# A change to a kernel

A Trainium2 kernel in raw Bass. Each change is traced through the code before it is run; then its result is given, and at the end why.

## The inputs

From the reference program:

~~~python
D_MODEL = 1024
BATCH = 1
SEQ = 256
DEPTH = 2
CTX_LEN = 256
GRID_W = 64
N_MIXERS = 4
Q_BLOCK = 128
ROPE_THETA = 10000.0
NORM_EPS = 1e-6
N_MOD = 9
D_FF = 2816
NEG_INF = -1e30
DA_QK_DIM = 64
DA_HEADS = D_MODEL // (2 * DA_QK_DIM)
DA_V_DIM = 2 * DA_QK_DIM
DA_QKV = 2 * DA_HEADS * 2 * DA_QK_DIM + DA_HEADS * DA_V_DIM
GA_HEAD_DIM = 128
GA_HEADS = D_MODEL // GA_HEAD_DIM
GA_KV_HEADS = 2
MLA_HEADS = 16
MLA_Q_RANK = 256
MLA_KV_RANK = 128
MLA_NOPE_DIM = 64
MLA_ROPE_DIM = 32
MLA_V_DIM = 64
SWA_HEAD_DIM = 64
SWA_HEADS = D_MODEL // SWA_HEAD_DIM
SWA_KV_HEADS = 2
WINDOW = 128
BAND = Q_BLOCK + 2 * WINDOW
DEPTH_2 = 1
HEAD_DIM = 64
DSA_GROUPS = ((128, 1), (512, 4), (2048, 16))
DSA_HEADS_PER_GROUP = 4
DSA_HEADS = DSA_HEADS_PER_GROUP * len(DSA_GROUPS)
MOBA_HEADS = 8
MOBA_BLOCK = 256
MOBA_TOPK = 3
MOBA_Q_CHUNK = 64
D_FF_2 = ((8 * D_MODEL // 3 + 127) // 128) * 128
DSA_WIDTH = DSA_HEADS * HEAD_DIM
MOBA_WIDTH = MOBA_HEADS * HEAD_DIM
EPS = 1e-6
NEG = -1e30
def setup_inputs(seed=0):
    out = dict(first_inputs(seed))
    for name, value in second_inputs(seed + 1).items():
        if name != "x":
            out[name + "_2"] = value
    return out
def setup_inputs(seed=0):
    import zlib
    import numpy as np
    out = dict(_drawn_inputs(seed))
    spreads = {}
    factors = {'da_subln': 4.321,
     'ga_q_norm': 8.0,
     'ga_k_norm': 8.0,
     'norm_ffn1_2': 8.0,
     'norm_mix_2': 8.0,
     'norm_ffn2_2': 23.447,
     'norm_final_2': 8.123}
    for name, (base, spread) in spreads.items():
        noise = np.random.default_rng([zlib.crc32(name.encode()), seed]).standard_normal(out[name].shape)
        drawn = base * np.exp(spread * noise) if base else spread * noise
        out[name] = __import__('jax').numpy.asarray(drawn.astype(out[name].dtype))
    for name, factor in factors.items():
        out[name] = (out[name] * factor).astype(out[name].dtype)
    return out
~~~

## The kernel

This version passes the check below. Parts that the changes do not touch are left out, as marked.

~~~python
import numpy as np
import concourse.bass as bass
import concourse.mybir as mybir
D = 1024
CH = D // 128
CTX, SEQ = 256, 256
TOK = CTX + SEQ
FULL, LAT = slice(0, TOK), slice(CTX, TOK)
DFF = 2816
FCH = DFF // 128
EPS = 1e-6
MASKED = -1e30
GRID_W = 64
THETA = 10000.0
RING = 6
# ... lines 16 to 18 left out
FULL_U = slice(0, 256)
TW = 1024
DA_HEADS, DA_QK = 8, 64
GA_HEADS, GA_KV, GA_DIM = 8, 2, 128
# ... lines 23 to 27 left out
ADA_SLOTS = 4
ADA_FIRST = 2 * CH
# ... lines 30 to 44 left out
def sub_blocks():
# ... lines 46 to 48 left out
    ada, at = {}, ADA_FIRST
# ... lines 50 to 57 left out
    for n, (kind, tok_in, tok_out, layer, part) in enumerate(spec):
# ... lines 59 to 75 left out
    for b in out:
        if b["kind"] == "ffn":
            cols[b["t_out"]:b["t_out"] + 3 * CH] = [128 * (k1 - k0) for k0, k1 in out_parts("ffn")] * CH
        elif b["kind"] == "b2":
            cols[b["t_body"] + 32:b["t_out"]:3] = [6 * 128] * CH
    return out, cols
def out_pieces(kind, tok):
    if tok == LAT:
        return [(j, LAT, {"ffn": 4 + j % 2, "b2": j % 2, "ga": (0, 1, 4, 5)[j % 4]}[kind]) for j in range(CH)]
    if kind == "ffn":
        tail = [(j, half) for half in halves(FULL) for j in range(6, CH)]
        return [(j, FULL, 4 + j % 2) for j in range(6)] + [(j, half, (4, 5, 0, 1)[i]) for i, (j, half) in enumerate(tail)]
    return [(2, LAT, 4), (3, LAT, 5), (0, FULL, 0), (1, FULL, 1)] + [(j, LAT, 4 + j % 2) for j in range(4, CH)] \
# ... lines 89 to 97 stand in the diff
    def item(what, s, g, tok, **more):
        nonlocal t, idx
        it = {"what": what, "s": s, "g": g, "tok": tok, "t": t, "idx": idx, "norm": False, "rope": False, **more}
        t, idx = t + 1, idx + 1
        return it
    if kind == "da":
        for h in range(DA_HEADS):
            items = [item("q", h, 0, FULL, rope=True, par=h % 3), item("k", h, 0, FULL, rope=True, par=h % 3),
                     item("v", h, 0, FULL, par=h % 3)]
            tiles = (2, 0, 3, 1) if h < DA_HEADS - 1 else (2, 3, 0, 1)
            sets.append({"s": h, "items": items, "q": items[:1], "k": items[1:2], "v": items[2:],
                         "units": [{"qt": qt, "keys": TOK if qt >= 2 else CTX, "ocol": qt * 128} for qt in tiles]})
    elif kind == "ga":
# ... lines 111 to 119 stand in the diff
            sets.append({"s": h, "items": items, "q": items[:1], "k": [made["k", g]], "v": [made["v", g]],
                         "units": [{"qt": qt, "keys": TOK, "ocol": qt * 128} for qt in (2, 3)]})
    else:
        for s in range(6):
            ng = 3 if s < 2 else 1
            items = [item(w, s, g, LAT, par=s % 2) for g in range(ng) for w in "qkv"]
            sets.append({"s": s, "items": items, "q": items[0::3], "k": items[1::3], "v": items[2::3],
                         "units": [{"qt": qt, "j": j, "keys": 128 * (qt + 1), "ocol": (2 * j + qt) * 128}
                                   for j in (0, 1) for qt in (1, 0)]})
    for st in sets:
        st["first_unit"] = U
        for u in st["units"]:
            u.update(U=U, set=st, tiles=u["keys"] // 128)
            U += 1
        st["last_unit"] = U - 1
        if kind == "da" and st["s"] == DA_HEADS - 1:
            st["outs"] = [{"s": st["s"], "tok": LAT, "after": U - 3}, {"s": st["s"], "tok": slice(0, CTX), "after": U - 1}]
        else:
# ... lines 138 to 145 stand in the diff
        nonlocal turns, ropes, norms, heads
        entry = [op, x, None]
        if op in ("ss", "rot", "vtr", "T", "oss"):
            entry[2] = turns
            turns += 1
        if op == "rot":
# ... lines 152 to 156 left out
        if op in ("ss", "vtr", "oss"):
            x["turn"] = entry[2]
# ... lines 159 to 170 left out
        u["blocks"] = [(g, kt) for g in range(len(u["set"]["v"])) for kt in range(u["tiles"])]
# ... lines 172 to 176 left out
    def add_part(part):
# ... lines 178 to 180 left out
        it, _, k1 = part
# ... lines 182 to 184 left out
    def prepare(n):
        op, it, _ = pending.pop(n)
        add(op, it)
        if op == "ss":
            pending.append(("rot", it, clock + 2))
        if op == "oss":
            normed_heads.append(it)
            if it["s"] == DA_HEADS - 1:
                after_scores()
                after_combination()
    def prepare_due():
        for n, (_, _, due) in enumerate(pending):
            if due <= clock:
                prepare(n)
                return
    def prepare_all(of):
        while True:
            n = next((n for n, (_, it, _) in enumerate(pending) if any(it is o for o in of)), None)
            if n is None:
                return
            prepare(n)
    def parts(s):
        if s >= len(sets):
# ... lines 208 to 220 stand in the diff
    for part in lead:
        begun.add(part[0]["idx"])
        add_part(part)
        prepare_due()
    units = [u for st in sets for u in st["units"]]
    if kind == "b2":
        filler = [(n, k, k + 2, 0) for n in range(2) for k in range(0, CH, 2)]
    else:
        last = sets[-1]["s"]
        filler = [(d, k, min(k + 2, last), min(k + 2, last)) for k in range(0, last, 2) for d in range(2)]
    def fill(count):
        nonlocal clock
        while count and filler and filler[0][3] <= done:
# ... lines 234 to 237 left out
    for U in range(len(units) + LAG):
        done = heads
# ... lines 240 to 291 left out
    done = len(sets)
# ... lines 293 to 295 left out
def build(nc, A):
    F32, F32R = mybir.dt.float32, mybir.dt.float32r
    ACT, ALU, AX = mybir.ActivationFunctionType, mybir.AluOpType, mybir.AxisListType
    BLOCKS, COLS = sub_blocks()
# ... lines 300 to 308 left out
    def region(start):
        at = [start]
        def take(name, shape, dt=F32):
            t = nc.alloc_sbuf_tensor_at(name, [128, *shape], dt, offset=at[0])
            at[0] += (int(np.prod(shape)) * 4 + 31) // 32 * 32
            return t
        return take, at
    take, _ = region(H0)
    h = take("h", [CH, TOK])
    take, _ = region(U0)
    u_hi, u_lo = take("u_hi", [CH, TOK], F32R), take("u_lo", [CH, TOK], F32R)
    take, _ = region(U0)
    y = take("y", [CH, TOK])
    take, _ = region(U0)
    final = take("final", [CH, SEQ])
    take, _ = region(GU0)
    gu_hi, gu_lo = take("gu_hi", [FCH, TOK], F32R), take("gu_lo", [FCH, TOK], F32R)
    take, _ = region(GU0 + 4 * TOK * 4)
    first_a = take("first_a", [7, D])
    take, _ = region(GU0 + FCH * TOK * 4)
    first_b = take("first_b", [9, D])
    take, _ = region(U0)
    sq_first = take("sq_first", [CH, TOK])
    take, _ = region(U0 + CH * TOK * 4)
    lam_t = take("lam_t", [2, DA_QK])
    take, _ = region(GU0 + (FCH - ADA_FREE) * TOK * 4)
    ada_hi = take("ada_hi", [2, D])
    take, _ = region(GU0 + (2 * FCH - ADA_FREE) * TOK * 4)
    ada_lo = take("ada_lo", [2, D])
    take, _ = region(U0 + CH * TOK * 4)
    ada_out = take("ada_out", [ADA_SLOTS, D])
    take, _ = region(GU0)
    v1 = take("v1", [4, TOK])
    take, at = region(GU0)
    q_st, k_st = take("q_st", [1536]), take("k_st", [1536])
    vT = take("vT", [768])
    v_st = take("v_st", [1536])
    prob = take("prob", [2, 1024])
    pcomb = take("pcomb", [2, 768])
    probT = take("probT", [2, 768])
    rope_a, rope_b = take("rope_a", [SEQ]), take("rope_b", [SEQ])
# ... lines 350 to 356 stand in the diff
    mg_hi, mg_lo = take("mg_hi", [CH, SEQ], F32R), take("mg_lo", [CH, SEQ], F32R)
    dist = take("dist", [NDIST])
    sbias = take("sbias", [2, 768])
    assert at[0] <= RING0
    take, _ = region(MIX0 - (2 * SEQ + 2 * 768 + 2 * 768 + 2048) * 4)
    sig_a, sig_b, mg = take("sig_a", [2, SEQ]), take("sig_b", [2, SEQ]), take("mg", [2, SEQ])
    take, _ = region(RING0)
    w_raw, w_hi = take("w_raw", [RING, TW]), take("w_hi", [RING, TW], F32R)
    take, _ = region(RING0)
    w_lo = take("w_lo", [RING, TW], F32R)
    take, at = region(MISC0)
# ... lines 368 to 371 left out
    ones = take("ones", [128])
    rstd = take("rstd", [TOK])
    sqsum = rstd
    sq = take("sq", [2, TOK])
    s_up = sq
    ada_sum = take("ada_sum", [2, 2])
    silu_c, silu_t = take("silu_c", [2, D]), take("silu_t", [CH, 2])
    stat = take("stat", [4, 8])
    small = take("small", [16])
# ... lines 381 to 387 stand in the diff
    eps = small[:, 0:1]
    neg_lam = small[:, 1:2]
    sem = nc.alloc_semaphore
    raw_landed = [sem(f"raw_landed{i}") for i in range(RING)]
    ada_landed = [sem(f"ada_landed{i}") for i in range(ADA_SLOTS)]
    hi_ready, lo_ready, tile_used = sem("hi_ready"), sem("lo_ready"), sem("tile_used")
# ... lines 394 to 414 left out
    for kind in ("da", "ga", "b2"):
# ... lines 416 to 427 left out
    def width(tok):
        return tok.stop - tok.start
# ... lines 430 to 447 left out
        (_, m), = conds({**b, "tok": LAT})
# ... lines 449 to 453 left out
        (_, m), = conds(b)
# ... lines 455 to 466 left out
    def full_chunks(idx):
        return range(2 * (idx - 3), 2 * (idx - 2)) if 3 <= idx < 7 else ()
    def bank_before(b, i):
        return max((k for k in range(i) if b["pieces"][k][2] == b["pieces"][i][2]), default=None)
    def piece_end(b, i):
        j, tok, _ = b["pieces"][i]
        if b["split"] and tok == LAT:
            splits = [x for x in BLOCKS if x["split"] and x["n"] < b["n"]]
            return lat_done, sum(len(tail_of(x, LAT)) for x in splits) + tail_of(b, LAT).index(i) + 1
        parts = len(out_parts(b["kind"]))
        return tile_used, b["t_out"] + parts * (j + 1)
    LATE = {"ffn": {"m": 0, "v3": 1}, "da": {"r1": 0, "r4": 1, "m": 2, "v0": 3, "v2": 4, "v4": 5}}
    def late_piece(b, point):
        n = LATE[b["kind"]].get(point) if b["split"] else None
        return None if n is None else tail_of(b, halves(FULL)[1])[n]
# ... lines 482 to 489 stand in the diff
        return it["par"] * room + it.get("place", it["g"]) * SEQ
    def item_stage(it):
        n = width(it["tok"])
        if it["what"] == "v":
            off = it["g"] * SEQ
            return vT[:, off:off + n]
        off = place_of(it)
        return (q_st if it["what"] == "q" else k_st)[:, off:off + n]
    def latents(it):
        off = place_of(it) + width(it["tok"]) - SEQ
        return (q_st if it["what"] == "q" else k_st)[:, off:off + SEQ]
# ... lines 501 to 503 left out
    def scores_of(kind, u):
        b0 = 4 + 2 * (u["U"] % 2)
        if kind == "da":
# ... lines 507 to 509 left out
    def pv_bank(kind, s, tok=LAT):
# ... lines 511 to 527 left out
    def _(sp):
# ... lines 529 to 532 left out
        def load_ada(phase, n, slot):
            if n >= ADA_FIRST + ADA_SLOTS:
                sp.wait_ge(m_done, n - ADA_SLOTS + 1)
            sp.dma_start(ada_tile(phase, slot), A["ada_w"][n]).then_inc(ada_landed[slot], 16)
        def load(src, t):
            if t >= RING:
                sp.wait_ge(tile_used, t - RING + 1)
            sp.dma_start(w_raw[:, t % RING, 0:COLS[t]], src).then_inc(raw_landed[t % RING], 16)
# ... lines 541 to 552 left out
        for b in BLOCKS:
            t0 = b["t_body"]
            if b["kind"] == "ffn":
                first, body_steps, out_tiles = b["ada"]
# ... lines 557 to 559 left out
                if body_steps and t0:
                    sp.wait_ge(tile_used, t0)
# ... lines 562 to 567 left out
                for j in range(CH):
# ... lines 569 to 571 left out
                    if out_tiles and j < len(ADA_OUT):
                        sp.wait_ge(tile_used, b["t_out"])
                        sp.wait_ge(m_done, first)
                        for x in range(sum(ADA_OUT[:j]), sum(ADA_OUT[:j + 1])):
                            load_ada("output", first + x, x % ADA_SLOTS)
            elif b["kind"] == "b2":
                load_whole(A["b2_qkv"], t0, 0, RING)
                sp.wait_ge(tile_used, t0)
# ... lines 580 to 594 left out
    def _(pool):
        def rest(t):
            slot, cols = t % RING, COLS[t]
# ... lines 598 to 608 left out
    def _(act):
        logs = [0]
        scalar = nc.scalar
        def head(t):
            slot, cols = t % RING, COLS[t]
            act.wait_ge(raw_landed[slot], 16 * (t // RING + 1))
            scalar.activation(w_hi[:, slot, 0:cols], w_raw[:, slot, 0:cols], ACT.Copy).then_inc(hi_ready, 1)
        def tile_done(t):
            act.wait_ge(tile_used, t + 1)
        made = [0]
# ... lines 619 to 638 left out
        for c in range(CH):
            if c % 4 == 0:
                act.wait_ge(h_in[c // 4], 16)
            scalar.activation(sq_first[:, c, :], h[:, c, :], ACT.Square).then_inc(first_sq, 1)
        def square(nb, p, tok, c):
# ... lines 644 to 646 left out
            scalar.activation(sq_of(c, tok), h[:, c, tok], ACT.Square).then_inc(hsq_ready, 1)
# ... lines 648 to 687 left out
        def piece_square(b, i):
# ... lines 689 to 692 left out
            scalar.activation(sq[:, i % 2, tok], psum[:, bank, tok], ACT.Square).then_inc(ysq_ready, 1)
        def transition(b, nb):
            t0 = nb["t_body"] if nb["n"] < len(BLOCKS) else N_TILES
            def at(point):
# ... lines 697 to 744 left out
        def output(b):
            parts, pieces = out_parts(b["kind"]), b["pieces"]
# ... lines 747 to 768 left out
            for i, (j, tok, _) in enumerate(pieces):
                for p in range(len(parts)):
                    t = b["t_out"] + len(parts) * j + p
                    tile_done(t)
                    if b["layer"] is not None and p == len(parts) - 1:
                        piece_square(b, i)
                    refill(t)
                if b["layer"] is None:
                    if nb.get("raw"):
                        u_high(nb, 0, LAT, j)
                    square(nb, 0, LAT, j)
        def mixer(b):
            kind = b["kind"]
            S = MS[kind]
# ... lines 783 to 789 stand in the diff
                    refill(x["t"])
                    for c in full_chunks(x["idx"]):
                        act.wait_ge(full_v, c + 1)
                        scalar.activation(u_hi[:, c, FULL_U], h[:, c % 4, FULL_U], ACT.Copy).then_inc(full_hi, 1)
# ... lines 794 to 807 stand in the diff
                refill(x["t"])
            for op, x, turn in order:
                if op == "first":
                    for it in x:
                        evacuate(it)
                elif op == "proj":
                    if x[2] == CH:
                        evacuate(x[0])
                elif op == "ss":
                    act.wait_ge(S["turn_ready"], turn + 1)
# ... lines 818 to 821 left out
                elif op == "S":
# ... lines 823 to 827 left out
                    for m in range(2 if kind == "da" else 1):
                        if kind == "da":
                            src = scores_of(kind, x)[:, m, :]
                        else:
                            src = scores_of(kind, x) if kind == "ga" else sbias[:, U % 2, 0:n]
# ... lines 833 to 835 left out
                elif op == "T":
                    u, a, e = x
                    act.wait_ge(S["turn_ready"], turn + 1)
                    scalar.activation(probT[:, u["U"] % 2, a * 128:e * 128], psum[:, TURN[turn % 2], 0:(e - a) * 128],
                                      ACT.Copy).then_inc(turn_freed(S, turn)[0], 1)
                    if kind == "da" and u["set"]["s"] == DA_HEADS - 1:
                        heads_to(min(b["t_out"] + 4 + u["U"] - u["set"]["first_unit"], b["t_out"] + RING - 1))
                elif op == "O":
                    act.wait_ge(S["pv_ready"], x["after"] + 1)
                    s, tok = x["s"], x["tok"]
                    if kind == "da":
                        if last_oss is not None:
                            act.wait_ge(S["turn_ready"], last_oss + 1)
                        if tok == FULL:
                            last_oss = x["turn"]
                        scalar.activation(o_sq[:, tok], psum[:, pv_bank(kind, s, tok), tok], ACT.Square).then_inc(S["osq_ready"], 1)
                    elif kind == "ga":
                        scalar.activation(o_hi[:, s, LAT], psum[:, pv_bank(kind, s), LAT], ACT.Copy).then_inc(S["ohi_ready"], 1)
# ... lines 854 to 858 left out
                elif op == "oss":
                    act.wait_ge(S["turn_ready"], turn + 1)
# ... lines 861 to 866 left out
        def gates(b):
            scalar.preload_act_table_set(SIG_SET)
            t0 = b["t_body"] + 30
            for j in range(CH):
                for n, sig in ((0, sig_a), (1, sig_b)):
                    tile_done(t0 + 3 * j + n)
                    scalar.activation(sig[:, j % 2, :], psum[:, 4 * (j % 2) + n, 0:SEQ], ACT.Sigmoid).then_inc(sig_ready, 1)
# ... lines 874 to 888 left out
    def _(dve):
# ... lines 890 to 893 left out
        vec.memset(ones[:, :], 1.0).then_inc(set_up, 1)
# ... lines 895 to 908 left out
        def dot(tile, c, q, junk, out, behind=1):
            dve.wait_ge(ada_dot, q - behind + ADA0)
# ... lines 911 to 927 left out
        def ada_tile_in(n, slot):
            dve.wait_ge(ada_landed[slot], 16 * (1 + (n - ADA_FIRST) // ADA_SLOTS))
# ... lines 930 to 950 left out
        def hacc(nb, p, tok, c):
            if c == 0:
                return
            done = (CH - 1) * (nb["np"] + p) + c - 1
            dve.wait_ge(hsq_ready, CH * (nb["np"] + p) + c + 1)
            if c > 1:
                dve.wait_ge(hacc_ready, done)
# ... lines 958 to 963 left out
        def v_part(nb, p, tok, c, r=None):
# ... lines 965 to 988 left out
        def piece(b, i):
# ... lines 990 to 992 left out
            if b["split"] or i + 1 < len(b["pieces"]):
                if b["ac"] + i:
                    dve.wait_ge(yacc_ready, b["ac"] + i)
                vec.tensor_tensor(sqsum[:, tok], sqsum[:, tok], sq[:, i % 2, tok], ALU.add).then_inc(yacc_ready, 1)
# ... lines 997 to 1000 left out
        def transition(b, nb):
            def at(point):
# ... lines 1003 to 1064 left out
        def ffn_body(b):
            tok, f = b["tok"], b["f"]
            n0, first, _ = b["ada"]
            for m in range(FCH):
                j = m % 2
                if m < 2 * first:
                    for x in range(2):
                        slot = (2 * m + x) % ADA_SLOTS
# ... lines 1073 to 1076 left out
                if b["raw"]:
                    if m == 0:
                        dve.wait_ge(rstd_h_ready, b["np"] + 1)
                    dve.wait_ge(tile_used, b["t_body"] + 2 * m + 1)
# ... lines 1081 to 1085 left out
                    dve.wait_ge(tile_used, b["t_body"] + 2 * m + 2)
# ... lines 1087 to 1092 left out
                dve.wait_ge(tile_used, b["t_body"] + 2 * m + 2)
# ... lines 1094 to 1139 left out
        def mixer(b):
            kind = b["kind"]
            S = MS[kind]
            order, _, n_first = plans[kind]
# ... lines 1144 to 1148 left out
            def combine(u):
# ... lines 1150 to 1155 left out
                if U >= 2:
                    dve.wait_ge(S["turn_ready"], t_turn[U - 2] + 1)
                out = pcomb[:, U % 2, 0:n]
                if kind != "da":
                    vec.tensor_scalar(out, prob[:, U % 2, 0:n], stat[:, U % 4, 6:7], None, ALU.mult).then_inc(S["pc_ready"], 1)
                    return
                vec.tensor_tensor(stat[:, U % 4, 7:8], stat[:, U % 4, 7:8], neg_lam, ALU.mult)
                vec.tensor_scalar(prob[:, U % 2, 0:n], prob[:, U % 2, 0:n], stat[:, U % 4, 6:7], None, ALU.mult)\
                   .then_inc(S["comb_part"], 1)
                dve.wait_ge(S["comb_part"], U + 1)
                vec.scalar_tensor_tensor(out=out, in0=prob[:, U % 2, 512:512 + n], scalar=stat[:, U % 4, 7:8],
# ... lines 1167 to 1173 stand in the diff
                for c in full_chunks(it["idx"]):
                    if c >= 4:
                        dve.wait_ge(full_lo, c - 3)
                    vec.scalar_tensor_tensor(out=h[:, c % 4, FULL_U], in0=h[:, c, LAT], scalar=raw_gain(b, c), in1=rstd[:, LAT],
                                             op0=ALU.mult, op1=ALU.mult).then_inc(full_v, 1)
                    if c % 2:
# ... lines 1180 to 1190 left out
            for op, x, turn in order:
# ... lines 1192 to 1202 left out
                    vec.scalar_tensor_tensor(out=item_stage(x), in0=item_stage(x), scalar=gain, in1=rs[:, x["tok"]],
                                             op0=ALU.mult, op1=ALU.mult).then_inc(S["normed"], 1)
                elif op == "rot":
                    if x["norm"]:
                        dve.wait_ge(S["normed"], x["norm_n"])
                    dve.wait_ge(S["turn_ready"], turn + 1)
# ... lines 1209 to 1211 left out
                    vec.tensor_tensor(rope_b[:, :], psum[:, TURN[turn % 2], 0:SEQ], sin, ALU.mult).then_inc(turn_freed(S, turn)[0], 1)
                    dve.wait_ge(*turn_freed(S, turn))
                    vec.tensor_tensor(latents(x), rope_a[:, :], rope_b[:, :], ALU.add).then_inc(S["qk_ready"], 1)
                elif op == "vtr":
                    dve.wait_ge(S["turn_ready"], turn + 1)
                    n = width(x["tok"])
                    vec.tensor_copy(v_st[:, place_of(x):place_of(x) + n], psum[:, TURN[turn % 2], 0:n])\
                       .then_inc(turn_freed(S, turn)[0], 1)
                elif op == "C":
                    combine(x)
                elif op == "S":
# ... lines 1223 to 1225 left out
                    if kind == "b2":
# ... lines 1227 to 1237 left out
                        src = sbias[:, U % 2, 0:ng * n]
                    else:
                        src = scores_of(kind, x)
                    vec.tensor_reduce(stat[:, U % 4, 0:maps], src, AX.X, ALU.max, negate=True).then_inc(S["max_part"], 1)
# ... lines 1242 to 1277 left out
        def gates(b):
            t0 = b["t_body"] + 30
            for j in range(CH):
                bank = 4 * (j % 2)
                dve.wait_ge(sig_ready, 2 * j + 2)
                dve.wait_ge(tile_used, t0 + 3 * j + 3)
# ... lines 1284 to 1308 left out
    def _(pe):
        mm = nc.tensor.matmul
        pe.wait_ge(set_up, 2)
        def blocks(slot, out, moving, ks, first=0, start=True, stop=True, ready=None, rest_ready=None):
            for n, k in enumerate(ks):
                if ready is not None:
                    ready(k)
                w = slice((first + n) * 128, (first + n + 1) * 128)
                x_hi, x_lo = moving(k)
                mm(out, w_hi[:, slot, w], x_hi, start=start and n == 0, stop=False)
                mm(out, w_lo[:, slot, w], x_hi, start=False, stop=False)
                if rest_ready is not None:
                    rest_ready(k)
                last = mm(out, w_hi[:, slot, w], x_lo, start=False, stop=stop and n == len(ks) - 1)
            return last
        def split(t):
            pe.wait_ge(lo_ready, t + 1)
            return t % RING
        def y_sum(b, p):
# ... lines 1328 to 1332 left out
            if b["split"]:
                mm(psum[:, SUMS, tok], ones[:, :], sqsum[:, tok], start=True, stop=True).then_inc(yss_ready, 1)
# ... lines 1335 to 1337 left out
            mm(psum[:, SUMS, tok], ones[:, :], sq[:, last % 2, tok], start=False, stop=True).then_inc(yss_ready, 1)
        def last_norm(b, p):
            return BLOCKS[b["n"] + 1]["np"] + p
        def h_sum(nb, p, tok=None):
            tok = tok or halves(FULL)[p]
            if two_halves(nb):
                pe.wait_ge(hacc_ready, (CH - 1) * (nb["np"] + p + 1))
                mm(psum[:, SUMS, tok], ones[:, :], sq_of(CH - 1, tok), start=True, stop=True).then_inc(hss_ready, 1)
                return
            pe.wait_ge(hacc_ready, (CH - 1) * (nb["np"] + p + 1) - 1)
            mm(psum[:, SUMS, tok], ones[:, :], sq_of(CH - 2, tok), start=True, stop=False)
            pe.wait_ge(hsq_ready, CH * (nb["np"] + p + 1))
            mm(psum[:, SUMS, tok], ones[:, :], sq_of(CH - 1, tok), start=False, stop=True).then_inc(hss_ready, 1)
        def normed(tok):
            return lambda k: (u_hi[:, k, tok], u_lo[:, k, tok])
        def keep_clock(bank, count=8):
            for _ in range(count):
                mm(psum[:, bank, 0:128], ones[:, :], ones[:, :], start=True, stop=True)
# ... lines 1356 to 1358 left out
        def first_phase(b, tiles, extra=()):
            before = BLOCKS[b["n"] - 1] if b["n"] else None
            split = before is not None and before["split"]
            parts = halves(b["tok"])
            waited = set()
            def run(p, t, bank, ks):
                if p == 0 and t not in waited:
                    waited.add(t)
                    pe.wait_ge(lo_ready, t + 1)
# ... lines 1368 to 1381 stand in the diff
                        for t, bank, _ in tiles[a:e]:
                            last = run(0, t, bank, [k])
                            if k == CH - 1:
                                last.then_inc(tile_used, 1)
                    if a == 0:
                        h_sum(b, 0, LAT)
                return
            for a, e in ((0, 2), (2, 4)):
                if a and split:
                    pe.wait_ge(y_evac, before["pc"] + len(before["pieces"]) - 2)
                for k in range(2):
                    for t, bank, _ in tiles[a:e]:
                        run(0, t, bank, [k])
                if split and a == 0 and before["kind"] == "ffn":
                    y_sum(before, 1)
            for k in range(2, CH):
                if split and before["kind"] == "da" and k == 4:
                    y_sum(before, 1)
# ... lines 1400 to 1426 stand in the diff
            mm(psum[:, SUMS, :], ones[:, :], sq_first[:, CH - 1, :], start=True, stop=True).then_inc(first_sum, 1)
            def shift(c):
                pe.wait_ge(shift_in[c], 16)
                if c == 0:
                    pe.wait_ge(first_rstd, 1)
                if c >= 2:
                    pe.wait_ge(shift_ready, c - 1)
                for k in range(CH):
                    last = mm(psum[:, SUMS + c % 2, 0:2], first_tile(CH + c)[:, k * 128:(k + 1) * 128], silu_t[:, k, :],
                              start=k == 0, stop=k == CH - 1)
                last.then_inc(shift_sum, 1)
            def run(t, bank, tok, k):
                if k == 0:
                    pe.wait_ge(lo_ready, t + 1)
                last = blocks(t % RING, psum[:, bank, tok], normed(tok), [k], first=k, start=k == 0, stop=k == CH - 1,
                              **u_chunk(b, 1))
                if k == CH - 1:
                    last.then_inc(tile_used, 1)
# ... lines 1445 to 1457 left out
        def ffn_body(b):
            tok, t0 = b["tok"], b["t_body"]
            tiles = [(t0 + n, pair_bank(n // 2) + n % 2, tok) for n in range(6)]
# ... lines 1461 to 1471 left out
            for m in range(3 if tok == FULL and b["n"] else 2, FCH):
                pe.wait_ge(g_ready, FCH * b["f"] + m)
                for n in range(2):
                    wide = columns_of(b, tok)
                    blocks(split(t0 + 2 * m + n), psum[:, pair_bank(m) + n, wide], normed(wide), range(CH)).then_inc(tile_used, 1)
            pe.wait_ge(g_ready, FCH * b["f"] + 20 + PAIR0)
        def output(b):
            n = b["n"]
            parts = out_parts(b["kind"])
            if b["kind"] == "ffn":
                ready = lambda k: pe.wait_ge(gu_ready, FCH * b["f"] + k + 1 + PAIR0)
                moving = lambda tok: lambda k: (gu_hi[:, k, tok], gu_lo[:, k, tok])
            elif b["kind"] == "b2":
                ready = lambda k: pe.wait_ge(merged_ready, max(k, CH - 2) + 1 + PAIR0)
                moving = lambda tok: lambda k: (mg_hi[:, k, :], mg_lo[:, k, :])
            else:
                ready = lambda k: pe.wait_ge(MS[b["kind"]]["olo_ready"], k + 1)
                if b["kind"] == "da":
                    ctx_ready = lambda k: pe.wait_ge(MS["da"]["olo_ready"], k + 2)
                moving = lambda tok: lambda k: (o_hi[:, k, tok], o_lo[:, k, tok])
# ... lines 1492 to 1494 left out
            for i, (j, tok, bank) in enumerate(b["pieces"]):
# ... lines 1496 to 1502 left out
                for p, (k0, k1) in enumerate(parts):
                    t = b["t_out"] + len(parts) * j + p
                    ends = p == len(parts) - 1
# ... lines 1506 to 1508 left out
                    else:
                        slot, at = split(t), k0
                        for hook, run in ((y_hook, lambda: y_sum(b, 0)), (h_hook, lambda: h_sum(BLOCKS[n + 1], 0))):
                            if hook and i in late and hook[0] == late.index(i) and k0 < hook[1] < k1:
                                blocks(slot, psum[:, bank, tok], moving(tok), range(at, hook[1]), first=at - k0,
                                       start=at == 0, stop=False)
                                at = hook[1]
                                run()
                        if b["kind"] == "da" and i == 0:
                            blocks(slot, psum[:, bank, tok], moving(tok), range(0, 4), stop=False, ready=ready)
                            at = 4
# ... lines 1520 to 1522 left out
                    if not (b["split"] and tok == LAT):
                        last.then_inc(tile_used, 1)
                    elif ends:
                        last.then_inc(lat_done, 1)
        def mixer(b):
            kind = b["kind"]
            S = MS[kind]
            order, n_items, n_first = plans[kind]
# ... lines 1531 to 1533 left out
            def item_ready(it):
                if it["rope"]:
                    pe.wait_ge(S["qk_ready"], it["rope_n"])
                else:
                    pe.wait_ge(S["proj_evac"], it["idx"] + 1)
            def turn_wait(turn):
                if turn == 0:
                    pe.wait_ge(S["proj_evac"], 2)
                if turn >= 2:
# ... lines 1543 to 1552 stand in the diff
                    if b["raw"] and x["idx"] >= RAW_ITEMS:
                        moving = normed(FULL_U)
# ... lines 1555 to 1568 stand in the diff
                        pe.wait_ge(S["normed"], x["norm_n"])
                    else:
                        pe.wait_ge(S["proj_evac"], x["idx"] + 1)
                    turn_wait(turn)
                    mm(psum[:, TURN[turn % 2], 0:SEQ], rot, latents(x), start=True, stop=True).then_inc(S["turn_ready"], 1)
                elif op == "vtr":
                    pe.wait_ge(S["proj_evac"], x["idx"] + 1)
                    turn_wait(turn)
                    src = item_stage(x)
                    for kt in range(width(x["tok"]) // 128):
                        last = nc.tensor.transpose(psum[:, TURN[turn % 2], kt * 128:(kt + 1) * 128],
                                                   src[:, kt * 128:(kt + 1) * 128], ident)
                    last.then_inc(S["turn_ready"], 1)
                elif op == "S":
                    U, st, n = x["U"], x["set"], x["keys"]
                    if U == 0:
                        pe.wait_ge(S["proj_evac"], n_first)
# ... lines 1586 to 1596 left out
                    if kind == "ga":
                        q = latents(st["q"][0])[:, x["qt"] * 128 - CTX:x["qt"] * 128 - CTX + 128]
                        k0 = place_of(st["k"][0])
                        last = mm(out, q, k_st[:, k0:k0 + n], start=True, stop=True)
                    elif kind == "da":
                        for m in range(2):
                            rows = slice(64 * m, 64 * m + 64)
                            q0, k0 = place_of(st["q"][0]) + x["qt"] * 128, place_of(st["k"][0])
                            last = mm(out[:, m, :], q_st[rows, q0:q0 + 128], k_st[rows, k0:k0 + n], start=True, stop=True)
                    else:
                        rows = slice(64 * x["j"], 64 * x["j"] + 64)
                        for g in range(len(st["v"])):
                            q0, k0 = place_of(st["q"][g]) + x["qt"] * 128, place_of(st["k"][g])
# ... lines 1610 to 1612 left out
                elif op == "T":
                    u, a, e = x
                    pe.wait_ge(S["pc_ready"], u["U"] + 1)
                    turn_wait(turn)
# ... lines 1617 to 1619 left out
                    last.then_inc(S["turn_ready"], 1)
                elif op == "PV":
                    st, U = x["set"], x["U"]
                    done = x["turns"] + [it["turn"] for it in st["v"]]
                    for bank in range(2):
                        if any(n % 2 == bank for n in done):
                            pe.wait_ge(*turn_freed(S, max(n for n in done if n % 2 == bank)))
# ... lines 1627 to 1640 left out
                elif op == "early":
                    d, k0, k1 = x
                    if d + k0 == 0:
                        pe.wait_ge(S["proj_evac"], n_items)
                    if kind == "b2":
# ... lines 1646 to 1648 left out
                        if k1 == CH:
                            last.then_inc(tile_used, 1)
                    else:
                        t = b["t_out"] + d
                        pe.wait_ge(S["olo_ready"], k1)
# ... lines 1654 to 1660 left out
        def oss(entry):
            _, x, turn = entry
            S, tok = MS["da"], x["tok"]
            pe.wait_ge(S["osq_ready"], x["n"] + 1)
            pe.wait_ge(*turn_freed(S, turn - 2))
            mm(psum[:, TURN[turn % 2], tok], ones[:, :], o_sq[:, tok], start=True, stop=True).then_inc(S["turn_ready"], 1)
        def gates(b):
            t0 = b["t_body"] + 30
            branch = lambda k: (y_hi[:, k, :], y_lo[:, k, :])
            def chunk(j, early=False):
                bank = 4 * (j % 2)
                if not early:
                    pe.wait_ge(merged_ready, j + 1)
                    for n in range(2):
                        t = t0 + 3 * j + n
                        blocks(split(t), psum[:, bank + n, 0:SEQ], normed(FULL_U), range(CH)).then_inc(tile_used, 1)
                slot = split(t0 + 3 * j + 2)
                if early:
                    pe.wait_ge(MS["b2"]["olo_ready"], 6)
                blocks(slot, psum[:, bank + 2, 0:SEQ], branch, range(0, 2))
                blocks(slot, psum[:, bank + 3, 0:SEQ], branch, range(2, 6), first=2).then_inc(tile_used, 1)
# ... lines 1682 to 1705 left out
def _tables():
# ... lines 1707 to 1712 left out
    def rope(dim):
# ... lines 1714 to 1727 left out
    parts = []
# ... lines 1729 to 1737 left out
def kernel(**inputs):
    import concourse.bacc as bacc
    from concourse.bass_utils import run_bass_kernel_spmd
    I = {k: np.asarray(v) for k, v in inputs.items()}
# ... lines 1742 to 1762 left out
    ga = _tiles(I["ga_w_in"][0])
# ... lines 1764 to 1781 left out
~~~

## The check

Each version is built for the chip and then run in the instruction-level simulator with its race detector on. The run must end, and the outputs must be finite and agree with the reference within bounds. A version can fail by a data race, a semaphore race, a deadlock, NaN or inf, wrong values, a read of memory that it has not written, or a refusal by the build. The simulator fills memory that was never written with NaN and refuses most reads of bytes that still belong to an earlier tile.

## Change 1, to the kernel above

~~~diff
--- before.py
+++ after.py
@@ -89,9 +89,10 @@
         + [(j, slice(0, CTX), (0, 1, 4, 5)[(j - 2) % 4]) for j in range(2, CH)]
 def out_parts(kind):
     return [(0, 8), (8, 15), (15, 22)] if kind == "ffn" else [(0, 8)]
-GA_ORDER = [("k", 0), ("v", 0), ("q", 0), ("q", 1), ("k", 1), ("q", 2), ("v", 1)] + [("q", h) for h in range(3, GA_HEADS)]
-LEAD = {"da": 4, "ga": 9}
-QUOTA = {"da": [3, 3, 3, 3] + [3, 3, 2] * 8, "ga": [2, 2, 3, 3, 3] + [2] * 7}
+GA_ORDER = [("q", 0), ("q", 1), ("k", 0), ("v", 0), ("q", 2), ("q", 3), ("k", 1), ("v", 1)] + [("q", h) for h in range(4, GA_HEADS)]
+FIRST_ITEMS = {"da": 5, "ga": 6, "b2": 4}
+LEAD = {"da": 1, "ga": 6}
+QUOTA = {"da": [3, 3, 3, 3] + [3, 3, 2] * 8, "ga": [2, 2] + [1, 2] * 4 + [1, 1]}
 FILLS = {"da": [0] * 28 + [1, 1, 2, 2, 1, 1], "ga": [0] * 12 + [2, 2, 1, 1, 1, 1], "b2": [0] * 21 + [3, 3, 3, 3, 3]}
 def mixer_plan(kind, t0):
     sets, t, idx, U = [], t0, 0, 0
@@ -111,9 +112,9 @@
         made = {}
         for w, n in GA_ORDER:
             if w == "q":
-                made[w, n] = item("q", n, 0, LAT, norm=True, rope=True, par=0, place=n % 3)
+                made[w, n] = item("q", n, 0, LAT, norm=True, rope=True, par=0, place=n % 6, slot=n % 2)
             else:
-                made[w, n] = item(w, n, 0, FULL, norm=w == "k", rope=w == "k", par=n)
+                made[w, n] = item(w, n, 0, FULL, norm=w == "k", rope=w == "k", par=n, slot=2)
         for h in range(GA_HEADS):
             g = h // (GA_HEADS // GA_KV)
             items = [made["q", h]] + [made[w, g] for w in "kv" if h % (GA_HEADS // GA_KV) == 0]
@@ -138,8 +139,11 @@
             st["outs"] = [{"s": st["s"], "tok": FULL if kind == "da" else LAT, "after": U - 1}]
     for n, x in enumerate(x for st in sets for x in st["outs"]):
         x["n"] = n
+    squares = []
     for n, it in enumerate(sorted((it for st in sets for it in st["items"] if it["norm"]), key=lambda it: it["idx"])):
         it["sq"] = n
+        it["square_before"] = next((x for x in reversed(squares) if x["slot"] == it["slot"]), None)
+        squares.append(it)
     order, turns, ropes, norms, clock, pending = [], 0, 0, 0, 0, []
     heads = done = 0
     def add(op, x):
@@ -208,13 +212,16 @@
             return []
         return [(it, k, k + 2) for it in sets[s]["items"] if it["idx"] not in begun for k in range(0, CH, 2)]
     every = sorted((it for st in sets for it in st["items"]), key=lambda it: it["idx"])
-    first = every[:3 if kind == "ga" else 4]
+    first = every[:FIRST_ITEMS[kind]]
     begun = set(it["idx"] for it in first)
     add("first", first)
     clock += 16
     for it in first:
         if it["norm"] or it["rope"] or it["what"] == "v":
             pending.append(("ss" if it["norm"] else "rot" if it["rope"] else "vtr", it, clock))
+    if kind == "ga":
+        pending = [pending[n] for n in (0, 2, 3, 1, 4, 5)]
+        prepare(0)
     stream = [(it, k, k + 2) for it in every[len(first):] for k in range(0, CH, 2)]
     lead = stream[:LEAD[kind]] if kind != "b2" else parts(0)
     stream = stream[len(lead):]
@@ -350,7 +357,7 @@
     MIX0 = at[0]
     o_hi, o_lo = take("o_hi", [CH, TOK], F32R), take("o_lo", [CH, TOK], F32R)
     o_raw, o_sq, rs = take("o_raw", [TOK]), take("o_sq", [TOK]), take("rs", [TOK])
-    n_sq = take("n_sq", [2, TOK])
+    n_sq = take("n_sq", [3, TOK])
     assert at[0] <= RING0
     take, at = region(MIX0)
     y_hi, y_lo = take("y_hi", [6, SEQ], F32R), take("y_lo", [6, SEQ], F32R)
@@ -381,7 +388,7 @@
     assert at[0] <= nc.sbuf_usable_end, at[0] - nc.sbuf_usable_end
     psum = nc.alloc_psum_tensor("psum", [128, 8, 512], F32)
     PVB, SUMS, RSTD = 2, 6, 7
-    ITEM_BANKS = (2, 3, 4, 5)
+    ITEM_BANKS = {"da": (2, 3, 4, 5, 0), "ga": (2, 3, 4, 5, 0, 1), "b2": (2, 3, 4, 5)}
     PAIR_BANKS = (2, 4, 0)
     TURN = (3, 7)
     ident, rot = tab[:, 0:128], tab[:, 128:256]
@@ -482,8 +489,8 @@
     HEADS_AT = {"r3": 0, "r6": 1, "m": 2, "v0": 3, "v4": 4, "v7": 5}
     def pair_bank(m):
         return PAIR_BANKS[m % 3]
-    def item_bank(it, n_first):
-        return ITEM_BANKS[it["idx"]] if it["idx"] < n_first else it["idx"] % 2
+    def item_bank(kind, it):
+        return ITEM_BANKS[kind][it["idx"]] if it["idx"] < FIRST_ITEMS[kind] else it["idx"] % 2
     plans = {b["kind"]: mixer_plan(b["kind"], b["t_body"]) for b in BLOCKS if b["kind"] != "ffn"}
     def place_of(it):
         room = TOK if it["tok"] == FULL else 3 * SEQ
@@ -783,7 +790,6 @@
             order, _, n_first = plans[kind]
             scale = {"da": DA_QK ** -0.5, "ga": GA_DIM ** -0.5, "b2": 1.0}[kind]
             normed, last_oss = 0, None
-            ss_turn = {}
             def evacuate(x):
                 tile_done(x["t"])
                 if b["raw"] and x["idx"] < RAW_ITEMS:
@@ -794,14 +800,13 @@
                     return
                 if b["raw"] and x["idx"] == RAW_ITEMS:
                     act.wait_ge(S["proj_evac"], RAW_ITEMS)
-                src = psum[:, item_bank(x, n_first), x["tok"]]
+                src = psum[:, item_bank(kind, x), x["tok"]]
                 dst = item_stage(x)
                 if x["norm"]:
-                    if x["sq"] >= 2:
-                        act.wait_ge(S["turn_ready"], ss_turn[x["sq"] - 2] + 1)
-                    ss_turn[x["sq"]] = x["turn"]
+                    if x["square_before"]:
+                        act.wait_ge(S["turn_ready"], x["square_before"]["turn"] + 1)
                     scalar.activation(dst, src, ACT.Copy)
-                    scalar.activation(n_sq[:, x["sq"] % 2, x["tok"]], src, ACT.Square).then_inc(S["proj_evac"], 1)
+                    scalar.activation(n_sq[:, x["slot"], x["tok"]], src, ACT.Square).then_inc(S["proj_evac"], 1)
                 else:
                     s = HEAD64 ** -0.5 if kind == "b2" and x["what"] == "q" else 1.0
                     scalar.activation(dst, src, ACT.Copy, scale=s).then_inc(S["proj_evac"], 1)
@@ -1167,7 +1172,7 @@
                                          in1=prob[:, U % 2, 0:n], op0=ALU.mult, op1=ALU.add).then_inc(S["pc_ready"], 1)
             def evacuate(it):
                 dve.wait_ge(tile_used, it["t"] + 1)
-                src = psum[:, item_bank(it, n_first), it["tok"]]
+                src = psum[:, item_bank(kind, it), it["tok"]]
                 s = HEAD64 ** -0.5 if it["what"] == "q" else 1.0
                 vec.scalar_tensor_tensor(out=item_stage(it), in0=src, scalar=s, in1=rstd[:, it["tok"]],
                                          op0=ALU.mult, op1=ALU.mult).then_inc(S["proj_evac"], 1)
@@ -1368,14 +1373,11 @@
                 half = columns_of(b, parts[p])
                 return blocks(t % RING, psum[:, bank, half], normed(half), ks, first=ks[0], start=ks[0] == 0,
                               stop=ks[-1] == CH - 1, **u_chunk(b, p))
-            def ends(n, p):
-                if p == len(parts) - 1:
-                    full = [i for i, (_, _, tok) in enumerate(tiles) if tok == b["tok"]]
-                    return len(tiles) - n if n == full[-1] else 1
-                return 0
-            def done(last, count):
-                if count:
-                    last.then_inc(tile_used, count)
+            def done(last, n, p):
+                full = tiles[n][2] == b["tok"]
+                if p == (len(parts) - 1 if full else 0):
+                    behind = sum(x[2] != b["tok"] for x in extra) if full and n == len(tiles) - 1 else 0
+                    last.then_inc(tile_used, 1 + behind)
             if before is not None and before["layer"] is None and b["raw"]:
                 for a, e in ((0, 2), (2, 4)):
                     for k in range(CH):
@@ -1400,27 +1402,24 @@
                 for n, (t, bank, _) in enumerate(tiles):
                     last = run(0, t, bank, [k])
                     if k == CH - 1:
-                        done(last, ends(n, 0))
+                        done(last, n, 0)
             if len(parts) == 1:
                 return
             for n, (t, bank, _) in enumerate(extra):
                 if split and n == 0:
                     pe.wait_ge(y_evac, before["pc"] + len(before["pieces"]))
                 run(0, t, bank, range(CH))
-                if split and n == 0:
+                if split and n == (1 if b["kind"] == "ga" else 0):
                     h_sum(b, 1)
-            if split and not extra:
-                keep_clock(0, {"da": 4, "ga": 18}[b["kind"]])
-                h_sum(b, 1)
-                keep_clock(0, 8)
             full = [(n, t, bank) for n, (t, bank, tok) in enumerate(tiles) if tok == b["tok"]]
             for k in range(6):
                 for n, t, bank in full:
                     run(1, t, bank, [k])
             for n, t, bank in full:
-                done(run(1, t, bank, range(6, CH)), ends(n, 1))
-            for t, bank, _ in extra:
-                run(1, t, bank, range(CH)).then_inc(tile_used, 1)
+                done(run(1, t, bank, range(6, CH)), n, 1)
+            for t, bank, tok in extra:
+                if tok == b["tok"]:
+                    run(1, t, bank, range(CH)).then_inc(tile_used, 1)
         def start_phase(b, tiles):
             pe.wait_ge(silu_t_ready, 1)
             pe.wait_ge(first_sum, CH - 1)
@@ -1543,10 +1542,11 @@
                     pe.wait_ge(*turn_freed(S, turn - 2))
             for op, x, turn in order:
                 if op == "first":
-                    first_phase(b, [(it["t"], item_bank(it, n_first), it["tok"]) for it in x])
+                    tiles = [(it["t"], item_bank(kind, it), it["tok"]) for it in x]
+                    first_phase(b, tiles[:4], tiles[4:])
                 elif op == "proj":
                     x, k0, k1 = x
-                    if x["idx"] >= n_first + 2 and k0 == 0:
+                    if x["idx"] >= 6 and k0 == 0:
                         pe.wait_ge(S["proj_evac"], x["idx"] - 1)
                     slot = split(x["t"]) if k0 == 0 else x["t"] % RING
                     moving = normed(x["tok"])
@@ -1555,14 +1555,14 @@
                         if x["idx"] == RAW_ITEMS and k0 == 0:
                             pe.wait_ge(full_hi, CH)
                             pe.wait_ge(full_lo, CH)
-                    last = blocks(slot, psum[:, item_bank(x, n_first), x["tok"]], moving, range(k0, k1), first=k0,
+                    last = blocks(slot, psum[:, item_bank(kind, x), x["tok"]], moving, range(k0, k1), first=k0,
                                   start=k0 == 0, stop=k1 == CH)
                     if k1 == CH:
                         last.then_inc(tile_used, 1)
                 elif op == "ss":
                     pe.wait_ge(S["proj_evac"], x["idx"] + 1)
                     turn_wait(turn)
-                    mm(psum[:, TURN[turn % 2], x["tok"]], ones[:, :], n_sq[:, x["sq"] % 2, x["tok"]], start=True, stop=True)\
+                    mm(psum[:, TURN[turn % 2], x["tok"]], ones[:, :], n_sq[:, x["slot"], x["tok"]], start=True, stop=True)\
                         .then_inc(S["turn_ready"], 1)
                 elif op == "rot":
                     if x["norm"]:
~~~

### Trace

1. The hunks, in order.
 - `GA_ORDER` becomes q0 q1 k0 v0 q2 q3 k1 v1 q4..q7, indices 0 to 11. `FIRST_ITEMS` is 5/6/4 and `LEAD` is 1/6; `QUOTA` for ga is reshaped.
 - ga items: q gets `place=n % 6`, `slot=n % 2`; k and v get `slot=2`.
 - `square_before` links each normed item to the previous user of its `n_sq` slot.
 - `first` takes `FIRST_ITEMS`. For ga, `pending` is permuted and `prepare(0)` is called before the lead.
 - `n_sq` grows from 2 to 3 rows, 2 KiB more per partition.
 - `ITEM_BANKS` is per kind: da adds bank 0, ga adds banks 0 and 1.
 - ACT's `evacuate` waits `turn_ready` by `square_before`; the DVE's takes the new bank call.
 - `first_phase`: new `done`, `h_sum` moved, `keep_clock` gone, LAT extras skip part 1.
 - PE mixer: tiles are split 4 + rest, the proj wait starts at idx 6, and ss reads `n_sq[slot]`.

2. Indices and places. q place is at most 5, so `place_of` is at most 5*256 = 1280, ending at 1536, the size of `q_st`. k0 is at par 0, columns 0 to 511 of `k_st`; k1 is at 512. In bounds. q6 takes q0's columns; whether head 0's scores are ordered before it depends on the plan and on omitted lines.

3. Does `tile_used` still count in tile order? In ga, q0 and q1 (LAT) each give +1 at p == 0. q2 and q3 run whole in `run(0, ..., range(CH))` with no increment. Then k0 gives +1 at p == 1, and v0 (n == 3) gives 1 + behind = 1 + 2 = 3. Total: 2 + 1 + 3 = 6 tiles. The Trainium skill's TensorE page says matmuls complete in program order, so q2 and q3 are complete when the +3 lands. In da, four FULL tiles give +1 each and k1 gives +1 in the last loop, so 5. In b2, one part, each tile gives +1. Closed.

4. Are the new banks free? ga banks 0 and 1 hold the last two output pieces of the block before. The printed `if split and n == 0: pe.wait_ge(y_evac, before["pc"] + len(before["pieces"]))` stands before the first extra and covers both. For idx 6 (bank 0), `pe.wait_ge(S["proj_evac"], x["idx"] - 1)` is 5, so item 4 has been evacuated. In da, idx 4 is in bank 0, idx 5 in bank 1 needs no earlier item evacuated, and idx 6 waits 5. In b2, idx 4 and 5 open banks 0 and 1 and idx 6 waits 5, as before. Closed.

5. Which squares share a slot? Sorted by idx, the normed items up to k1 are q0 slot 0, q1 slot 1, k0 slot 2, q2 slot 0, q3 slot 1, k1 slot 2. So q2's `square_before` is q0, q3's is q1, k1's is k0. Both q2 and q3 lie inside the "first" operation.

6. Which turns do those get? `pending` is built in index order: q0 ss, q1 ss, k0 ss, v0 vtr, q2 ss, q3 ss. The permutation (0, 2, 3, 1, 4, 5) gives q0, k0, v0, q1, q2, q3. `prepare(0)` issues ss(q0), turn 0, and appends rot(q0) at the end. The lead parts then call `prepare_due()` after each part, and every initial due is already reached. After part 1: ss(k0), turn 1. After part 2: vtr(v0), turn 2. After part 3: ss(q1), turn 3.

7. ACT on "first". It runs `for it in x: evacuate(it)` over all six items, and only then reaches any "ss" entry.
 - q0, q1, k0, v0 have no square before them (v0 is not normed): `proj_evac` reaches 4 once `tile_used` has all six.
 - q2 waits `turn_ready` >= 0 + 1. Can PE supply it? PE has left `first_phase`; ss(q0) needs `proj_evac` >= 1 and `turn_wait(0)` needs 2. Both hold, so turn 0 fires. q2 goes through and `proj_evac` is 5.
 - q3 waits `turn_ready` >= q1's turn + 1 = 4.

8. PE meanwhile. After ss(q0): k1 part 0 waits `proj_evac` >= 5, met. ss(k0), turn 1: `proj_evac` >= 3, and `turn_wait(1)` has no `turn - 2`; `turn_ready` becomes 2. k1 part 2 runs. vtr(v0): `proj_evac` >= 4 is met, then `turn_wait(2)` runs `pe.wait_ge(*turn_freed(S, turn - 2))`, that is, the release of turn 0 in bank 3.

9. Who releases turn 0? It is the sum of squares of q0. ACT's branch `elif op == "ss": act.wait_ge(S["turn_ready"], turn + 1)` is the consumer that makes `rs`; the lines after that wait are left out, so the increment itself is unseen. The DVE's printed norm line reads `rs[:, x["tok"]]` and not that bank. ACT waits for the turn itself, so the release must follow ACT's ss work, whether ACT or the DVE behind it posts it. ACT's ss(q0) entry stands after "first" in the same in-order stream, and ACT is held in "first" at q3.

10. Could anything else raise `turn_ready` to 4? Only PE increments it, in `order`, and PE is held at turn 2 with the value 2. The DVE here waits on a product of ACT. The cycle is: ACT at q3 needs turn 3; PE at turn 2 needs turn 0 freed; that release needs ACT past q3. No timing changes it. The earlier `prepare(0)` serves only q2's slot, not q3's.

11. Was this cycle absent before? The old "first" for ga held k0, v0, q0: squares 0 and 1, neither with `sq >= 2`, so ACT reached the ss entries without such a wait. The new waits are the cause.

12. The rest. `h_sum(b, 1)` runs after the first extra in da and the second in ga; `keep_clock` only wrote scratch sums to bank 0. The `n_sq` growth is 2 KiB in a region whose start is left out, so no total can be formed. In da and b2 no item is normed, so `square_before` has no effect there, and da shows no stall from its fifth first item.

13. Weighing. The ring, bank and count changes hold on the printed lines. The cycle in ga is met on every schedule, once the build succeeds and the run reaches that block. The remaining doubt is an omitted line that might free turn 0 without ACT. Forecast: the simulator stops with ACT waiting for `turn_ready` 4 and PE waiting for turn 0's release.

Verdict before the run: it deadlocks (chance of passing: 6 in 100).

### Result

The version deadlocked.

~~~text
DeadlockException: Deadlock detected!
simulate(): machine quiescent with 48 timeline(s) still parked — deadlock:
  core 0 I-19707: parked on SemWait { wait: SyncWait { sync_type: semaphore, id: 205, ant_name: Some("ga_turn_free0"), wait_mode: sem_ge_imm, wait_value: Some(1), wait_reg: None }, receive_overhead_ns: 29 }
  core 0 I-2037: parked on SemWait { wait: SyncWait { sync_type: semaphore, id: 110, ant_name: Some("hi_ready"), wait_mode: sem_ge_imm, wait_value: Some(246), wait_reg: None }, receive_overhead_ns: 35 }
[cut]
~~~

## Trying a fix

Steps 8 to 10 found this fault: `ga_turn_free0` at wait value 1 is PE's wait for turn 0 at `vtr`. The permutation sets q1's square at turn 3. A repair must put it at turn 1, which needs no release. `hi_ready` 246 likely follows; the message is cut.

~~~diff
--- before.py
+++ after.py
@@ -221,5 +221,5 @@
             pending.append(("ss" if it["norm"] else "rot" if it["rope"] else "vtr", it, clock))
     if kind == "ga":
-        pending = [pending[n] for n in (0, 2, 3, 1, 4, 5)]
+        pending = [pending[n] for n in (0, 1, 2, 3, 4, 5)]
         prepare(0)
     stream = [(it, k, k + 2) for it in every[len(first):] for k in range(0, CH, 2)]
~~~

Turns 0 and 1 are now the squares of q0 and q1. Neither waits for a release, so q2 and q3 pass at `turn_ready` 1 and 2, and ACT reaches its ss entries. k0 and v0 take turns 2 and 3, still before v1's projection ends, so `vT` stays ordered. k1 waits for turn 2, issued earlier. The risks are the later rotation order, reuse of q0's columns by q6, and left-out waits hidden by the first fault. Chance of passing: 80 in 100.

The patched version passed the check.

The pass confirms that q1's square at turn 1 lets ACT leave "first", with `n_sq` still at 3 rows; the patched version was not run on a chip. The patch cures the fault. It gives up the early turns of k0 and v0, now 2 and 3, and leaves a permutation that does nothing and could be deleted. "A repair must put it at turn 1" is false: a slot of its own for q3's square would also do.

## Why change 1 failed

The rule comes from the code: an in-order engine cannot wait for a product whose chain needs work that the same engine does only after that wait. Before the change, the ga "first" entry held two normed items with a square slot each, so no reuse wait stood in it.

A chip would hang too: the debugging page of the Trainium skill names an unsatisfiable set of semaphore waits as a cause of kernel hangs. Not run.

The trace in hindsight. The forecast was right, and steps 5 to 10 decide the case and hold. Step 9 rested on left-out lines for the release after ACT's `turn_ready` wait, and the parked semaphore supports that inference. Step 2 left open whether q6 may overwrite q0's columns, and step 12 left the space total open. The failing build reached simulation, so the space doubt is settled. The patched version keeps `place=n % 6` and passed with the race detector on, which answers the q6 question for its order.

To carry over. When a change enlarges a batch that one engine evacuates in a single stretch, look for two items of the batch that share a buffer slot whose reuse waits on another engine. Then check that the other engine can reach the awaited instruction without work that the first engine does only after the batch.
